# A change to a kernel

A Trainium2 kernel in Tile for eight cores. Each change is traced through the code before it is run; then its result is given, and at the end why.

## The inputs

From the reference program:

~~~python
D_MODEL = 1024
BATCH = 1
SEQ = 1024
DEPTH = 1
N_MEM = 256
ML_HEADS = 4
ML_DIM = 1024
ML_HEAD_DIM = ML_DIM // ML_HEADS
ML_CHUNK = 128
HG_EXPAND = 128
HG_DIM = 1024
HG_HEADS = HG_DIM // HG_EXPAND
HG_VDIM = HG_DIM // HG_HEADS
HG_CHUNK = 64
X_HEADS = 4
X_HEAD_DIM = D_MODEL // X_HEADS
D_FF = 2816
CONV_W = 3
EPS = 1e-6
IN_SPLITS = (2 * ML_DIM, ML_DIM, ML_DIM, 4 * ML_HEADS,
             HG_DIM, HG_DIM, HG_DIM, HG_DIM, HG_DIM,
             D_MODEL, D_MODEL)
IN_DIM = 4 * ML_DIM + 4 * ML_HEADS + 5 * HG_DIM + 2 * D_MODEL
kernel_name = "hybrid_mlstm_hgrn2_gated_merge_encoder"
_drawn_inputs = setup_float32
def setup_float32(seed: int = 0) -> dict:
    key = jax.random.key(0)
    ks = jax.random.split(key, 26)
    f32 = jnp.float32
    def nrm(k, shape, scale):
        return jax.random.normal(k, shape, f32) * scale
    def gain(k, shape):
        return 1.0 + 0.02 * jax.random.normal(k, shape, f32)
    fbias_mask = jnp.array([0.0, 1.0, 0.0, 1.0], f32)[:, None]
    ml_gate_b = (fbias_mask * jnp.linspace(3.0, 6.0, ML_HEADS, dtype=f32)[None, :])[None] \
        + nrm(ks[6], (DEPTH, 4, ML_HEADS), 0.1)
    return {
        "x": nrm(ks[0], (BATCH, SEQ, D_MODEL), 1.0),
        "mem": nrm(ks[1], (BATCH, N_MEM, D_MODEL), 1.0),
        "norm_mix_g": gain(ks[2], (DEPTH, D_MODEL)),
        "w_in": nrm(ks[3], (DEPTH, D_MODEL, IN_DIM), D_MODEL ** -0.5),
        "ml_conv_w": nrm(ks[4], (DEPTH, CONV_W, 2 * ML_DIM), CONV_W ** -0.5),
        "ml_conv_b": nrm(ks[5], (DEPTH, 2 * ML_DIM), 0.02),
        "ml_gate_b": ml_gate_b,
        "ml_norm_g": gain(ks[7], (DEPTH, ML_DIM)),
        "hg_lb": nrm(ks[8], (2, DEPTH + 1, HG_DIM), 0.1),
        "hg_norm_g": gain(ks[9], (DEPTH, HG_DIM)),
        "w_branch_m": nrm(ks[10], (DEPTH, ML_DIM, D_MODEL), ML_DIM ** -0.5),
        "w_branch_h": nrm(ks[11], (DEPTH, HG_DIM, D_MODEL), HG_DIM ** -0.5),
        "w_out": nrm(ks[12], (DEPTH, D_MODEL, D_MODEL), D_MODEL ** -0.5),
        "norm_x_g": gain(ks[13], (DEPTH, D_MODEL)),
        "norm_mem_g": gain(ks[14], (DEPTH, D_MODEL)),
        "w_q_x": nrm(ks[15], (DEPTH, D_MODEL, D_MODEL), D_MODEL ** -0.5),
        "w_kv_x": nrm(ks[16], (DEPTH, D_MODEL, 2 * D_MODEL), D_MODEL ** -0.5),
        "w_o_x": nrm(ks[17], (DEPTH, D_MODEL, D_MODEL), D_MODEL ** -0.5),
        "norm_ffn_g": gain(ks[18], (DEPTH, D_MODEL)),
        "w_up": nrm(ks[19], (DEPTH, D_MODEL, 2 * D_FF), D_MODEL ** -0.5),
        "ffn_conv_w": nrm(ks[20], (DEPTH, CONV_W, D_FF), CONV_W ** -0.5),
        "ffn_conv_b": nrm(ks[21], (DEPTH, D_FF), 0.02),
        "w_down": nrm(ks[22], (DEPTH, D_FF, D_MODEL), D_FF ** -0.5),
        "norm_final_g": gain(ks[23], (D_MODEL,)),
    }
def setup_float32(seed=0):
    import zlib
    import numpy as np
    out = dict(_drawn_inputs(seed))
    spreads = {}
    factors = {'norm_mix_g': 3.933,
     'ml_conv_b': 64.0,
     'ml_norm_g': 21.671,
     'hg_lb': 8.0,
     'hg_norm_g': 8.0,
     'norm_x_g': 8.0,
     'norm_mem_g': 8.0,
     'norm_ffn_g': 14.424,
     'ffn_conv_b': 19.316,
     'norm_final_g': 8.441}
    for name, (base, spread) in spreads.items():
        noise = np.random.default_rng([zlib.crc32(name.encode()), seed]).standard_normal(out[name].shape)
        drawn = base * np.exp(spread * noise) if base else spread * noise
        out[name] = __import__('jax').numpy.asarray(drawn.astype(out[name].dtype))
    for name, factor in factors.items():
        out[name] = (out[name] * factor).astype(out[name].dtype)
    return out
def setup_inputs():
    return {k: jnp.asarray(v).astype(jnp.bfloat16) for k, v in setup_float32(0).items()}
~~~

## The kernel

This version passes the check below. Parts that the changes do not touch are left out, as marked.

~~~python
from concourse import mybir
import concourse.bass as bass
from concourse.masks import make_identity
from concourse.replica_groups import get_cc_xor_peer_info
F = mybir.dt.float32
B = mybir.dt.bfloat16
H = mybir.dt.float16
I32 = mybir.dt.int32
A = mybir.AluOpType
AF = mybir.ActivationFunctionType
AX = mybir.AxisListType
ALL8 = ("core_a", "core_b", "hbm")
GRP = [list(range(8))]
EPS = 1e-6
NEG = -1.0e30
def input_shard_spec():
    return {
        "ml_norm_g": (None, ("core_a", "core_b")),
        "hg_norm_g": (None, ALL8),
        "hg_lb": (None, None, ALL8),
    }
class K:
    pass
def rsqrt_pool(g, out, v):
    g.nc.gpsimd.tensor_tensor(out, v, g.mhalf[:, 0 : out.shape[1]], A.pow)
def setup_consts(g):
    nc, cp = g.nc, g.cp
    g.idb = cp.tile([128, 128], B, name="idb")
    make_identity(nc, g.idb[:])
    g.idh = cp.tile([128, 128], H, name="idh")
    make_identity(nc, g.idh[:])
    g.idf = cp.tile([128, 128], F, name="idf")
    make_identity(nc, g.idf[:])
    g.mhalf = cp.tile([128, 16], F, name="mhalf")
    nc.vector.memset(g.mhalf[:], -0.5)
    g.onesf = cp.tile([128, 128], F, name="onesf")
    nc.vector.memset(g.onesf[:], 1.0)
    g.onesb = cp.tile([128, 1], B, name="onesb")
    nc.vector.memset(g.onesb[:], 1.0)
    g.le = cp.tile([128, 128], F, name="le")
    g.ge = cp.tile([128, 128], F, name="ge")
    nc.gpsimd.affine_select(out=g.le[:], in_=g.onesf[:], pattern=[[1, 128]], compare_op=A.is_ge, fill=0.0, base=0, channel_multiplier=-1)
    nc.gpsimd.affine_select(out=g.ge[:], in_=g.onesf[:], pattern=[[-1, 128]], compare_op=A.is_ge, fill=0.0, base=0, channel_multiplier=1)
    g.zrow = cp.tile([128, 1], F, name="zrow")
    nc.vector.memset(g.zrow[:], 0.0)
    off = g.vpar * 64
    g.sel = cp.tile([40, 8], F, name="sel")
# ... lines 48 to 50 left out
    g.esel = cp.tile([128, 64], F, name="esel")
    nc.vector.tensor_copy(g.esel[:], g.idf[:, bass.ds(off, 64)])
    g.mown = []
    for d, m in ((0, g.le), (1, g.ge)):
        t = cp.tile([128, 64], F, name=f"mown{d}")
        nc.vector.tensor_scalar(t[:], m[:, bass.ds(off, 64)], -NEG, NEG, A.mult, A.add)
        g.mown.append(t)
def load_params(g, part):
    nc, cp, ins = g.nc, g.cp, g.ins
    v = lambda n: ins[n].rearrange("a (r c) -> (a r) c", c=128)
    if part == 0:
        rowa = cp.tile([8, 128], B, name="rowa")
        nc.sync.dma_start(out=rowa[:], in_=v("norm_mix_g"))
        pb = ps_tile(g)[:].bitcast(B)[:, 0:8]
        nc.tensor.transpose(pb, rowa[:], g.idb[0:8, 0:8])
        t = cp.tile([128, 8], F, name="gmix")
# ... lines 67 to 69 left out
    if part == 1:
        g.rows = rows = cp.tile([78, 128], B, name="rows")
# ... lines 72 to 76 left out
        g.gb = cp.tile([128, 16], B, name="gb")
        nc.sync.dma_start(out=g.gb[:], in_=ins["ml_gate_b"].rearrange("a g h -> a (g h)").to_broadcast([128, 16]))
        g.hgn = cp.tile([128, 128], B, name="hgn")
        nc.sync.dma_start(out=g.hgn[:], in_=ins["hg_norm_g"][:, :].to_broadcast([128, 128]))
        return
    g.frow = cp.tile([104, 128], B, name="frow")
# ... lines 83 to 86 left out
def make_params(g, part):
    nc, cp = g.nc, g.cp
# ... lines 89 to 92 left out
    p = cp.tile([128, n], F, name=f"prm{part}")
# ... lines 94 to 99 left out
    g.lb = cp.tile([128, 2], F, name="lb")
    dlt = cp.tile([128, 2], F, name="dlt")
# ... lines 102 to 104 left out
    g.olb = cp.tile([128, 2], F, name="olb")
    nc.vector.tensor_scalar(g.olb[:], g.lb[:], -1.0, 1.0, A.mult, A.add)
    g.nolb = cp.tile([128, 2], F, name="nolb")
    nc.vector.tensor_scalar(g.nolb[:], g.lb[:], 1.0, -1.0, A.mult, A.add)
    g.cw = cp.tile([128, 2, 4, 2], F, name="cw")
    g.mln = cp.tile([128, 2], F, name="mln")
    cw = p[:, 6:70].rearrange("p (j i r) -> p i j r", i=2, r=8)
    for r, (tile_i, half) in enumerate(((g.vpid, g.vpar), (g.vhd * 2 + (1 - g.vpar), 1 - g.vpar))):
        nc.vector.tensor_copy(g.cw[:, :, :, r : r + 1], cw[:, :, :, bass.ds(tile_i, 1)])
        nc.vector.tensor_copy(g.mln[:, r : r + 1], p[:, 4:6][:, bass.ds(half, 1)])
    g.ng["mem"] = p[:, 70:78]
def norm_rows(g, tiles, pool, jt=("t2k", 2), xt=("xh", 8)):
    nc = g.nc
    n = len(tiles)
    ss = pool.tile([128, n], F, tag="nss", bufs=4, name="nss")
    rs = pool.tile([128, n], F, tag="nrs", bufs=4, name="nrs")
    xn = []
    for i, t in enumerate(tiles):
        jk = pool.tile([128, 1024], B, tag=jt[0], bufs=jt[1], name=jt[0])
        if i % 2 == 0:
            nc.scalar.activation(jk[:], t, AF.Square, accum_out=ss[:, i : i + 1])
        else:
            nc.vector.scalar_tensor_tensor(jk[:], t, 1.0, t, A.mult, A.mult, accum_out=ss[:, i : i + 1])
    nc.vector.tensor_scalar(ss[:], ss[:], 1.0 / 1024, EPS, A.mult, A.add)
    rsqrt_pool(g, rs[:], ss[:])
    for i, t in enumerate(tiles):
        xh = pool.tile([128, 1024], H, tag=xt[0], bufs=xt[1], name=xt[0])
        nc.vector.tensor_scalar(xh[:], t, rs[:, i : i + 1], None, A.mult)
        xn.append(xh)
    return xn
def norm_cols(g, xn, dst, gain, ptag="ps"):
    nc = g.nc
    n = len(xn)
    for k in range(8):
        pt = ps_tile(g, ptag)
        pb = pt[:].bitcast(H)
        for i, t in enumerate(xn):
            nc.tensor.transpose(pb[:, i * 128 : (i + 1) * 128], t[:, k * 128 : (k + 1) * 128], g.idh[:])
        if k % 2 == 0:
            nc.vector.tensor_scalar(dst(k), pb[:, 0 : n * 128], gain[:, k : k + 1], None, A.mult)
        else:
            nc.scalar.activation(dst(k), pb[:, 0 : n * 128], AF.Copy, scale=gain[:, k : k + 1])
def ps_tile(g, tag="ps"):
    return g.pp.tile([128, 512], F, tag=tag, bufs=g.psb[tag], name=tag)
def proj_T(g, w, c0, rhs_of, n):
    pt = ps_tile(g)
    for k in range(8):
        g.nc.tensor.matmul(pt[:, 0:n], w[:, k, c0 : c0 + 128], rhs_of(k), start=k == 0, stop=k == 7)
    return pt
def kernel(tc, ins, outs):
    nc = tc.nc
    g = K()
    g.nc, g.tc, g.ins, g.outs = nc, tc, ins, outs
    g.spid = nc.sync.partition_id()
    g.vpid = nc.vector.partition_id()
    g.shd = g.spid // 2
    g.vhd = g.vpid // 2
    g.vpar = g.vpid % 2
    g.tpar = nc.tensor.partition_id() % 2
    with tc.sbuf_pool(name="cp", bufs=1) as cp, tc.sbuf_pool(name="wp", bufs=2) as wp:
        g.cp, g.wp = cp, wp
        g.kvr = cp.tile([128, 8, 512], H, name="kvr")
        g.rg = cp.tile([128, 8, 256], H, name="rg")
        g.rym = cp.tile([128, 8, 128], H, name="rym")
        g.ryh = cp.tile([128, 8, 128], H, name="ryh")
        g.W = {}
        g.w2cm = None
        phase1(g)
        phase2(g)
        g.w2cm.__exit__(None, None, None)
def phase1(g):
    nc, tc, ins = g.nc, g.tc, g.ins
    with tc.psum_pool(name="pp1", bufs=6) as pp, tc.sbuf_pool(name="p1", bufs=1) as p1:
        g.pp, g.p1 = pp, p1
        g.psb = {"ps": 3, "h": 2, "g": 1}
        z_cm = tc.sbuf_pool(name="zp", bufs=1, side="right")
        zp = z_cm.__enter__()
        g.zp = zp
        x_cm = tc.sbuf_pool(name="xp", bufs=1)
        xp = x_cm.__enter__()
        g.xp = xp
        xt = []
        for i in range(4):
            t = xp.tile([128, 2, 1024], B, tag="xt", bufs=4, name="xt")
            nc.sync.dma_start(out=t[:], in_=ins["x"][0, i * 256 : (i + 1) * 256, :].rearrange("(b p) c -> p b c", p=128))
            xt += [t[:, 0], t[:, 1]]
        setup_consts(g)
        load_params(g, 0)
        win = ins["w_in"][0].rearrange("(k p) c -> p k c", p=128)
        c128 = g.spid * 128
        def wload(src, tag, bufs, w, pool=zp):
            t = pool.tile([128, 8, w], B, tag=tag, bufs=bufs, name=tag)
            o = 0
            for s, n in src:
                nc.sync.dma_start(out=t[:, :, o : o + n], in_=s)
                o += n
            return t
        wff = wload([(win[:, :, bass.ds(c128 + 5136, 128)], 128)], "w2", 2, 128, xp)
        wfb = wload([(win[:, :, bass.ds(c128 + 6160, 128)], 128)], "w2", 2, 128, xp)
        wg = wload([(win[:, :, 4096:4112], 16)], "wg", 1, 16)
        whq = wload([(win[:, :, bass.ds(c128 + 4112, 128)], 128)], "w4", 4, 128)
        load_params(g, 1)
        wig = wload([(win[:, :, bass.ds(c128 + 7184, 128)], 128), (win[:, :, bass.ds(c128 + 8208, 128)], 128)], "w4", 4, 256)
        oth = (g.shd * 2 + (1 - g.spid % 2)) * 128
        wk = wload([(win[:, :, bass.ds(c128 + 1024, 128)], 128), (win[:, :, bass.ds(c128 + 2048, 128)], 128)], "w4", 4, 256)
        wq = wload([(win[:, :, bass.ds(c128, 128)], 128), (win[:, :, bass.ds(oth, 128)], 128)], "w4", 4, 256)
        wgt = wload([(win[:, :, bass.ds(c128 + 9232, 128)], 128), (win[:, :, bass.ds(c128 + 10256, 128)], 128)], "w4", 4, 256)
        wkvs = ins["w_kv_x"][0].rearrange("(k p) c -> p k c", p=128)
        wkv = wload([(wkvs[:, :, bass.ds(c128, 128)], 128), (wkvs[:, :, bass.ds(c128 + 1024, 128)], 128)], "w4", 4, 256)
        wo = wload([(win[:, :, bass.ds(c128 + 3072, 128)], 128), (win[:, :, bass.ds(oth + 3072, 128)], 128)], "w4", 4, 256)
        load_params(g, 2)
        for n in ("w_branch_m", "w_branch_h"):
            load_w(g, n, g.wp)
        t_cm = tc.sbuf_pool(name="tp", bufs=1, side="right")
        tp = t_cm.__enter__()
        g.tp = tp
        z = zp.tile([128, 8, 1096], H, name="z")
        nc.gpsimd.memset(z[:, :, 0:1], 0.0)
        nc.gpsimd.memset(z[:, :, 1025:1096], 0.0)
        sig = [xp.tile([128, 1024], F, tag="xt", bufs=4, name="xt") for _ in range(2)]
        for hh in range(2):
            norm_cols(g, norm_rows(g, xt[hh * 4 : hh * 4 + 4], xp), lambda k: z[:, k, 1 + hh * 512 : 513 + hh * 512], g.ng["mix"])
            for s, w in zip(sig, (wff, wfb)):
                pt = proj_T(g, w, 0, lambda k: z[:, k, 1 + hh * 512 : 513 + hh * 512], 512)
                nc.scalar.activation(s[:, hh * 512 : hh * 512 + 512], pt[:], AF.Sigmoid)
        make_params(g, 1)
        off = g.tpar * 64
        zq = [z[:, k, bass.ds(off, 1024)].rearrange("p (s t) -> p s t", t=128) for k in range(8)]
        gp = ps_tile(g)
        for b in range(8):
            for k in range(8):
                nc.tensor.matmul(gp[:, b * 16 : b * 16 + 16], z[:, k, 1 + b * 128 : 129 + b * 128], wg[:, k, :], start=k == 0, stop=k == 7)
        g4 = p1.tile([128, 8, 4], F, name="g4")
        gpv = gp[:, 0:128].rearrange("p (b q h) -> p b q h", b=8, q=4)
        gbv = g.gb[:].rearrange("p (q h) -> p q h", q=4)
        nc.vector.tensor_tensor(g4[:], gpv[:, :, :, bass.ds(g.vhd, 1)].rearrange("p b q h -> p b (q h)"), gbv[:, :, bass.ds(g.vhd, 1)].rearrange("p q h -> p (q h)").unsqueeze(1).to_broadcast([128, 8, 4]), A.add)
        xg = g4[:].rearrange("p b (d q) -> p q d b", q=2)
        ax = p1.tile([128, 2, 8], F, name="ax")
        nc.vector.scalar_tensor_tensor(ax[:], xg[:, 1], -1.0, xg[:, 1], A.mult, A.max)
        sg = p1.tile([128, 2, 8], F, name="sg")
        nc.scalar.activation(sg[:], ax[:], AF.Sigmoid)
        lsg = p1.tile([128, 2, 8], F, name="lsg")
        nc.scalar.activation(lsg[:], sg[:], AF.Ln)
        lf = p1.tile([128, 2, 8], F, name="lf")
        nc.vector.scalar_tensor_tensor(lf[:], xg[:, 1], 0.0, lsg[:], A.min, A.add)
        Pf, kh = [], []
        for d in range(2):
            s = sig[d]
            kk = p1.tile([128, 1024], H, name=f"kh{d}")
            nc.vector.tensor_scalar(kk[:], s[:], g.nolb[:, d : d + 1], g.olb[:, d : d + 1], A.mult, A.add)
            nc.scalar.activation(s[:], s[:], AF.Ln, bias=g.lb[:, d : d + 1], scale=g.olb[:, d : d + 1])
            P = p1.tile([128, 1025], F, name=f"P{d}")
# ... lines 257 to 260 left out
        qh = p1.tile([128, 1024], H, name="qh")
        for hh in range(2):
            pt = proj_T(g, whq, 0, lambda k: z[:, k, 1 + hh * 512 : 513 + hh * 512], 512)
            th = tp.tile([128, 512], H, tag="th", bufs=3, name="th")
            nc.scalar.activation(th[:], pt[:], AF.Tanh, scale=0.5)
            nc.vector.scalar_tensor_tensor(qh[:, hh * 512 : hh * 512 + 512], th[:], 1.0, pt[:], A.add, A.mult)
        vh = p1.tile([128, 8, 128], H, name="vh")
        gg = p1.tile([128, 8, 128], H, name="gg")
        for b2 in range(4):
# ... lines 270 to 275 left out
            th = tp.tile([128, 2, 128], H, tag="th", bufs=3, name="th")
            nc.scalar.activation(th[:], pv[:, :, 128:256], AF.Tanh, scale=0.5)
            nc.vector.scalar_tensor_tensor(gg[:, 2 * b2 : 2 * b2 + 2], th[:], 1.0, pv[:, :, 128:256], A.add, A.mult)
        nc.gpsimd.tensor_tensor(gg[:], gg[:], g.hgn[:].unsqueeze(1).to_broadcast([128, 8, 128]), A.mult)
        ysend = p1.tile([128, 8, 128], H, name="ysend")
        yhs = p1.tile([128, 8, 128], H, name="yhs")
        ml_gates(g, g4, lf)
        x_cm.__exit__(None, None, None)
        h_cm = tc.sbuf_pool(name="hgp", bufs=2, reuse_waits="tile")
        hp = h_cm.__enter__()
        hg = hgrn(g, hp, Pf, kh, qh, vh, gg, yhs)
        mt = tp.tile([128, 2, 1024], B, tag="row", bufs=2, name="row")
        nc.sync.dma_start(out=mt[:], in_=ins["mem"][0].rearrange("(b p) c -> p b c", p=128))
        og = p1.tile([128, 2, 512], H, name="og")
        gsend = tp.tile([128, 8, 256], H, tag="row", bufs=2, name="row")
        def fill():
            yield from ml_proj(g, z, zq, wk, wq, "k")
            mem_n = norm_rows(g, [mt[:, 0], mt[:, 1]], tp, ("t2h", 6), ("t2h", 6))
            yield
            yield from ml_proj(g, z, zq, wk, wq, "q")
            for gi in range(2):
                for hh in range(2):
                    pt = proj_T(g, wgt, gi * 128, lambda k: z[:, k, 1 + hh * 512 : 513 + hh * 512], 512)
                    th = tp.tile([128, 4, 128], H, tag="th", bufs=3, name="th")
                    nc.scalar.activation(th[:], pt[:].rearrange("p (s t) -> p s t", t=128), AF.Tanh, scale=0.5)
                    nc.vector.tensor_scalar(gsend[:, hh * 4 : hh * 4 + 4, gi * 128 : gi * 128 + 128], th[:], 0.5, 0.5, A.mult, A.add)
                    yield
            alltoall(g, g.rg, gsend)
            make_params(g, 2)
            mn = tp.tile([128, 8, 256], H, tag="row", bufs=2, name="row")
            norm_cols(g, mem_n, lambda k: mn[:, k, :], g.ng["mem"])
            yield
            kv_proj(g, mn, wkv)
            yield
            for ct in range(2):
                pt = proj_T(g, wo, ct * 128, lambda k: zq[k][:, :, 1:65], 512)
                th = tp.tile([128, 512], H, tag="th", bufs=3, name="th")
                nc.scalar.activation(th[:], pt[:], AF.Tanh, scale=0.5)
                nc.vector.tensor_scalar(og[:, ct], th[:], 1.0, g.mln[:, ct : ct + 1], A.add, A.mult)
                yield
        fl = fill()
        for i, _ in enumerate(hg):
            if i % 5 in (1, 4):
                next(fl, None)
        h_cm.__exit__(None, None, None)
        m_cm = tc.sbuf_pool(name="mlp", bufs=1, reuse_waits="tile")
        mp = m_cm.__enter__()
        decay = ml_decay(g, mp)
        hgrn_out(g, g.o_ps, 0, gg, yhs)
        alltoall(g, g.ryh, yhs)
        for _ in fl:
            pass
        t_cm.__exit__(None, None, None)
        z_cm.__exit__(None, None, None)
        g.w2cm = tc.sbuf_pool(name="w2p", bufs=3, side="right", reuse_waits="tile")
        g.w2p = g.w2cm.__enter__()
        for n in ("w_out", "w_q_x"):
            load_w(g, n, g.w2p, tag="v", after=g.ryh)
        ml_attn(g, mp, decay, og, ysend)
        alltoall(g, g.rym, ysend)
        m_cm.__exit__(None, None, None)
        load_w(g, "w_o_x", g.w2p, tag="v", after=g.rym)
def alltoall(g, dst, src):
    with g.tc.collective(replica_groups=GRP, shared_outs=[dst[:]], sems=1) as cc:
        (s,) = cc.sems
        inc = cc.remote_dma_broadcast_einops(dst[:], src[:], remote_sem=s, rearrange="R p S f -> S p R f")
        cc.wait_inc(s, inc, acquire=[dst[:]])
def branch(g, w, rhs, pts, og):
    for o in range(4):
        oc = og * 4 + o
        for kt in range(8):
            g.nc.tensor.matmul(pts[:, o * 128 : o * 128 + 128], g.W[w][:, kt, oc * 128 : oc * 128 + 128], rhs(kt), start=kt == 0, stop=kt == 7)
def load_w(g, name, pool, tag="w", after=None):
    t = pool.tile([128, 8, 1024], B, tag=tag, name=tag)
    if after is not None:
        g.nc.gpsimd.tensor_copy(t[0:1, 0, 0:1], after[0:1, 0, 0:1])
    g.nc.sync.dma_start(out=t[:], in_=g.ins[name][0].rearrange("(k p) c -> p k c", p=128))
    g.W[name] = t
    return t
def ml_proj(g, z, zq, wk, wq, part):
    nc, p1 = g.nc, g.p1
    def taps(shp):
        return [g.tp.tile(shp, H, tag="t2h", bufs=6, name="t2h") for _ in range(3)]
    def silu2(y, dst):
        nc.vector.tensor_tensor(y[1][:], y[1][:], y[0][:], A.add)
        nc.vector.tensor_tensor(y[1][:], y[1][:], y[2][:], A.add)
        nc.scalar.activation(y[0][:], y[1][:], AF.Tanh, scale=0.5)
        nc.vector.tensor_scalar(y[0][:], y[0][:], 1.0, None, A.add)
        nc.vector.tensor_tensor(dst, y[0][:], y[1][:], A.mult)
    if part == "k":
        g.kv2 = p1.tile([128, 2, 2048], H, name="kv2")
        y = taps([128, 1024])
        c = lambda j: g.cw[:, 1, j, 0:1]
        nc.vector.memset(y[0][:, 0:1], 0.0)
        nc.vector.memset(y[2][:, 1023:1024], 0.0)
        for hh in range(2):
            pt = proj_T(g, wk, 0, lambda k: z[:, k, 1 + hh * 512 : 513 + hh * 512], 512)
            o = hh * 512
            nc.scalar.activation(y[1][:, o : o + 512], pt[:], AF.Identity, scale=c(1), bias=c(3))
            n = 512 - hh
            nc.scalar.activation(y[0][:, o + 1 : o + 1 + n], pt[:, 0:n], AF.Copy, scale=c(0))
            f = 1 - hh
            nc.scalar.activation(y[2][:, o - 1 + f : o + 511], pt[:, f:512], AF.Copy, scale=c(2))
            yield
        silu2(y, g.kv2[:, 0, 0:1024])
        for b4 in range(2):
# ... lines 382 to 387 left out
            if b4 == 0:
                yield
        with g.tc.collective(replica_groups=GRP, shared_outs=[g.kv2[:, 1]], sems=2) as cc:
            arrived, passed = cc.sems
            note = cc.remote_sem_update_broadcast(passed).ins
            for arm in g.tc.SwitchCoreId([mybir.EngineType.Pool]):
                peer = get_cc_xor_peer_info(arm.logical, 1, node_id_4=arm.node_id_4)
                cc.remote_dma_fused([
                    bass.RemoteDMATransfer(
                        dma_engine_mask=peer.peer_dma_mask,
                        srcs=[g.kv2[:, 0]],
                        dsts=[bass.Dst(g.kv2[:, 1], rid=peer.peer_routing_id, pnc=peer.peer_pid, write_sem=arrived.sem)],
                    )
                ])
            cc.wait_inc(arrived, 16, acquire=[g.kv2[:, 1]])
            cc.wait_inc(passed, note.remote_sem_inc(), acquire=[g.kv2[:, 1]])
        yield
    elif part == "q":
        g.qT = p1.tile([128, 2, 512], H, name="qT")
# ... lines 407 to 420 left out
def hgrn(g, hp, Pf, kh, qh, vh, gg, yhs):
    nc = g.nc
    C80 = 80.0
    o_ps = [g.pp.tile([128, 4, 128], F, tag="o", bufs=2, name="o") for _ in range(2)]
    Kt = [hp.tile([128, 8, 4, 64], B, tag=f"Kt{d}", bufs=1, name=f"Kt{d}") for d in range(2)]
    att = [hp.tile([128, 8, 128], B, tag=f"att{d}", bufs=1, name=f"att{d}") for d in range(2)]
    dec = []
    for d in range(2):
# ... lines 429 to 432 left out
        dd = hp.tile([128, 8], F, tag=f"dec{d}", bufs=1, name=f"dec{d}")
# ... lines 434 to 438 left out
    for step, (d, hf) in enumerate(((0, 0), (1, 1), (0, 1), (1, 0))):
        P = Pf[d]
# ... lines 441 to 452 left out
        def arg(ref, nblk, blk, eng):
            a = hp.tile([128, 512], F, tag="arg", bufs=3, name="arg")
            eng.tensor_tensor(a[:].rearrange("p (c t) -> p c t", t=blk), seq.rearrange("p (c t) -> p c t", t=blk), ref.unsqueeze(2).to_broadcast([128, nblk, blk]), A.subtract)
            return a
        def ex(src, scale, shp):
            e = hp.tile(shp, B, tag="ex", bufs=3, name="ex")
            nc.scalar.activation(e[:], src, AF.Exp, scale=scale)
            return e
# ... lines 461 to 463 left out
        Qt = hp.tile([128, 512], B, tag="Qt", name="Qt")
        nc.vector.tensor_tensor(Qt[:], e[:], q, A.mult)
        yield
        ak = hp.tile([128, 8, 160], F, tag="ak", bufs=2, name="ak")
# ... lines 468 to 482 left out
        ek = hp.tile([128, 8, 160], B, tag="ek", bufs=2, name="ek")
# ... lines 484 to 494 left out
        Kx = hp.tile([128, 4, 64], B, tag="Kx", name="Kx")
        nc.vector.tensor_tensor(Kx[:], e[:], kv[:, :, kh_], A.mult)
        e = ex(av[:, :, qh_], sgn, [128, 4, 64])
        Qx = hp.tile([128, 4, 64], B, tag="Qx", name="Qx")
# ... lines 499 to 503 left out
        Qc = hp.tile([128, 512], B, tag="Qc", name="Qc")
        nc.vector.tensor_tensor(Qc[:], eq[:], q, A.mult)
        ed = ex(a1[:] if d == 0 else a0[:], -sgn, [128, 512])
        Kd = hp.tile([128, 512], B, tag="Kd", name="Kd")
# ... lines 508 to 529 left out
        kdn = hp.tile([128, 4, 128], B, tag="kdn", name="kdn")
        nc.vector.tensor_copy(kdn[:], pb[:, 0:512].rearrange("p (c t) -> p c t", t=128))
        up = ps_tile(g, "h")
# ... lines 533 to 536 left out
        for c in order:
# ... lines 538 to 544 left out
            if has_state:
                Sb = hp.tile([128, 128], B, tag=f"Sb{d}", bufs=3, name=f"Sb{d}")
                nc.scalar.copy(Sb[:], S32[d][:])
                nc.tensor.matmul(ot, Qc[:, c * 128 : c * 128 + 128], Sb[:], start=False, stop=last and c == order[3])
            Sn = hp.tile([128, 128], F, tag=f"S{d}", bufs=3, name=f"S{d}")
# ... lines 550 to 560 left out
def hgrn_out(g, o_ps, hf, gg, yhs):
    nc, tp = g.nc, g.tp
    ss = tp.tile([128, 4], F, tag="hss", bufs=2, name="hss")
    jk = tp.tile([128, 4, 128], F, tag="t2h", bufs=6, name="t2h")
# ... lines 565 to 567 left out
    rs = tp.tile([128, 4], F, tag="hrs", bufs=2, name="hrs")
    rsqrt_pool(g, rs[:], ss[:])
    y = tp.tile([128, 4, 128], H, tag="th", bufs=3, name="th")
# ... lines 571 to 576 left out
def ml_gates(g, g4, lf):
# ... lines 578 to 581 left out
    g.emo = mp.tile([128, 8], F, name="emo")
    ac = mp.tile([128, 40], F, name="ac")
    nc.vector.memset(ac[:], 0.0)
    rev = lambda d, t: t if d == 0 else t[:, ::-1]
    for d in range(2):
# ... lines 587 to 590 left out
        tot = mp.tile([128, 8], F, name=f"tot{d}")
        nc.vector.tensor_copy(tot[:], pt[:, 8:16])
        inc = mp.tile([128, 8], F, name=f"inc{d}")
        nc.vector.tensor_tensor_scan(rev(d, inc[:]), g.onesf[:, 0:8], rev(d, tot[:]), 0.0, A.mult, A.add)
        nc.vector.tensor_tensor(inc[:], inc[:], tot[:], A.subtract)
        Bn = mp.tile([128, 8], F, name=f"Bn{d}")
# ... lines 597 to 603 left out
    R = mp.tile([40, 128], F, name="R")
    bm = mp.tile([40, 1], F, name="bm")
    cr = mp.tile([1, 40], F, name="cr")
# ... lines 607 to 618 left out
    cc = mp.tile([40, 1], F, name="cc")
    nc.vector.tensor_copy(cc[:], pr[0:40, 64:65])
    Ro = mp.tile([40, 64], F, name="Ro")
    nc.vector.tensor_scalar(Ro[:], R[:, bass.ds(off, 64)], cc[:], None, A.max)
    X = g.tp.tile([40, 8, 64], F, tag="row", bufs=2, name="row")
    nc.vector.tensor_tensor(X[:], Ro[:].unsqueeze(1).to_broadcast([40, 8, 64]), g.sel[:].unsqueeze(2).to_broadcast([40, 8, 64]), A.mult)
    for d in range(2):
# ... lines 626 to 628 left out
        mb = mp.tile([128, 512], F, name=f"mbc{d}")
# ... lines 630 to 637 left out
        em = mp.tile([128, 4], F, name=f"em{d}")
# ... lines 639 to 642 left out
        ad = mp.tile([128, 8, 64], F, name=f"ad{d}")
# ... lines 644 to 646 left out
def a_bc(a):
    return a.unsqueeze(2).to_broadcast([128, 8, 64])
def kv_proj(g, mn, wkv):
    nc, tc = g.nc, g.tc
    kvs = g.tp.tile([128, 512], H, tag="th", bufs=3, name="th")
    pt = proj_T(g, wkv, 0, lambda k: mn[:, k, :], 256)
    for m in range(2):
        for k in range(8):
            nc.tensor.matmul(pt[:, 256 + m * 128 : 384 + m * 128], mn[:, k, m * 128 : m * 128 + 128], wkv[:, k, 128:256], start=k == 0, stop=k == 7)
    nc.scalar.copy(kvs[:], pt[:])
    with tc.collective(replica_groups=GRP, shared_outs=[g.kvr[:]], sems=1) as cc:
        (s,) = cc.sems
        inc = cc.remote_dma_broadcast_einops(g.kvr[:], kvs[:], remote_sem=s, repeat="R p f -> S p R f")
        cc.wait_inc(s, inc, acquire=[g.kvr[:]])
def ml_decay(g, mp):
    nc = g.nc
    g.Ps = []
    for d in range(2):
        D = mp.tile([128, 4608], B, name=f"D{d}")
# ... lines 666 to 671 left out
    def fill(j):
        if j < 7:
            nc.scalar.activation(g.Ps[0][:, j, (j + 1) * 64 : 512], g.mbc[0][:, (j + 1) * 64 : 512], AF.Exp, bias=g.acol[0][:, j : j + 1], scale=-1.0)
        if j > 0:
            nc.scalar.activation(g.Ps[1][:, j, 0 : j * 64], g.mbc[1][:, 0 : j * 64], AF.Exp, bias=g.acol[1][:, j : j + 1], scale=-1.0)
    return fill
def ml_attn(g, mp, decay, og, ysend):
    nc = g.nc
    SC = 1.0 / 64
    Ps = g.Ps
    ym = mp.tile([128, 4, 256], H, name="ym")
    num = [[None] * 4, [None] * 4]
    for d, tag in ((0, "o"), (1, "h")):
        for pair in range(2):
            pt = g.pp.tile([128, 512], F, tag=tag, bufs=2, name=tag)
# ... lines 687 to 689 left out
    h1 = mp.tile([128, 4, 256], F, name="h1")
    def pv(j):
        for d, ts in ((0, range(j // 2, 4)), (1, range(0, j // 2 + 1))):
            for t in ts:
                lhs = Ps[d][:, j, t * 128 : t * 128 + 128]
                if d == 0:
                    first, last = j == 0 and t % 2 == 0, j == 2 * t + 1 and t % 2 == 1
                else:
                    first, last = j == 4 * (t // 2) and t % 2 == 0, j == 7 and t % 2 == 1
                nc.tensor.matmul(num[d][t], lhs, g.kv2[:, :, 1024 + j * 128 : 1152 + j * 128], start=first, stop=last)
                nc.tensor.matmul(den[:, 2 * t + d : 2 * t + d + 1], lhs, g.onesb[:], start=j == 0 and d == 0 and t == 0, stop=j == 7 and d == 1 and t == 3)
# ... lines 701 to 710 left out
    ph = [ps_tile(g) for _ in range(2)]
    branch(g, "w_branch_h", lambda kt: g.ryh[:, kt, :], ph[0], 0)
    mh = mp.tile([128, 2], F, name="mh")
    nc.gpsimd.tensor_copy(mh[:], g.ryh[:, 0, 0:2])
    nc.gpsimd.memset(mh[:], -0.5)
    for t0 in (2, 0):
        rr = mp.tile([128, 4], F, tag="rr", bufs=2, name="rr")
# ... lines 718 to 721 left out
        ss = mp.tile([128, 2], F, tag="mss", bufs=2, name="mss")
        for i in range(2):
            t = t0 + i
            h0 = mp.tile([128, 256], F, tag="h0", bufs=4, name="h0")
            nc.scalar.activation(h0[:], num[0][t], AF.Copy, scale=rr[:, 2 * i : 2 * i + 1])
            nc.vector.scalar_tensor_tensor(h1[:, t], num[1][t], rr[:, 2 * i + 1 : 2 * i + 2], h0[:], A.mult, A.add)
            nc.scalar.activation(h0[:], h1[:, t], AF.Square, accum_out=ss[:, i : i + 1])
        nc.vector.tensor_scalar(ss[:], ss[:], 4.0 / 256, 4 * EPS, A.mult, A.add)
        rs = mp.tile([128, 2], F, tag="mrs", bufs=2, name="mrs")
        nc.gpsimd.tensor_tensor(rs[:], ss[:], mh[:], A.pow)
        pb = ps_tile(g, "g" if t0 else "ps")[:].bitcast(H)
        for i in range(2):
            t = t0 + i
            nc.vector.tensor_scalar(ym[:, t, :], h1[:, t], rs[:, i : i + 1], None, A.mult)
            for ct in range(2):
                nc.tensor.transpose(pb[:, ct * 256 + i * 128 : ct * 256 + i * 128 + 128], ym[:, t, ct * 128 : ct * 128 + 128], g.idh[:])
        for ct in range(2):
            dst = ysend[:, 2 * t0 : 2 * t0 + 4, :][:, :, bass.ds((g.vpar if ct == 0 else 1 - g.vpar) * 64, 64)]
            cs = lambda v: v.rearrange("p (s t) -> p s t", t=64)
            nc.vector.tensor_tensor(dst, cs(pb[:, ct * 256 : ct * 256 + 256]), cs(og[:, ct, t0 * 128 : t0 * 128 + 256]), A.mult)
    branch(g, "w_branch_h", lambda kt: g.ryh[:, kt, :], ph[1], 1)
    for i in range(2):
        nc.vector.tensor_tensor(g.rg[:, i * 4 : i * 4 + 4, 128:256], ph[i][:].rearrange("p (o t) -> p o t", t=128), g.rg[:, i * 4 : i * 4 + 4, 128:256], A.mult)
def rs_of(g, x, pool):
    nc = g.nc
    ss = pool.tile([128, 2], F, tag="rss", bufs=2, name="rss")
    for h in range(2):
        jk = pool.tile([128, 512], B, tag="rjk", bufs=2, name="rjk")
        nc.scalar.activation(jk[:], x[:, h * 512 : h * 512 + 512], AF.Square, accum_out=ss[:, h : h + 1])
    v = pool.tile([128, 1], F, tag="rv", bufs=2, name="rv")
    nc.vector.tensor_scalar(v[:], ss[:, 0:1], ss[:, 1:2], 1.0 / 1024, A.add, A.mult)
    nc.vector.tensor_scalar(v[:], v[:], EPS, None, A.add)
    rs = pool.tile([128, 1], F, tag="rrs", bufs=2, name="rrs")
    rsqrt_pool(g, rs[:], v[:])
    return rs
def x_T(g, x, ident, gain, dst):
    nc = g.nc
    for h in range(2):
        pt = ps_tile(g)
        for k in range(4):
            nc.tensor.matmul(pt[:, k * 128 : k * 128 + 128], x[:, (h * 4 + k) * 128 : (h * 4 + k + 1) * 128], ident[:], start=True, stop=True)
        nc.vector.tensor_tensor(dst(h), pt[:].rearrange("p (k t) -> p k t", t=128), gain[:, h * 4 : h * 4 + 4].unsqueeze(2).to_broadcast([128, 4, 128]), A.mult)
def phase2(g):
    nc, tc, ins = g.nc, g.tc, g.ins
    w2p = g.w2p
    with tc.psum_pool(name="pp2", bufs=6, reuse_waits="tile") as pp, tc.sbuf_pool(name="w3p", bufs=3, reuse_waits="tile") as w3p, tc.sbuf_pool(name="p2", bufs=1, reuse_waits="tile") as p2:
        g.pp = pp
        g.psb = {"ps": 6}
        W = g.W
        g.xo = p2.tile([128, 1024], B, name="xo")
        nc.gpsimd.tensor_copy(g.xo[0:1, 0:1], g.rym[0:1, 0, 0:1])
        nc.sync.dma_start(out=g.xo[:], in_=ins["x"][0, bass.ds(g.spid * 128, 128), :])
        up = ins["w_up"][0].rearrange("(k p) c -> p k c", p=128)
        dn = ins["w_down"][0].rearrange("(k p) c -> p k c", p=128)
        UP, DN = [], []
        cols = ((2816, 1024), (3840, 1024), (4864, 768), (0, 1024), (1024, 1024), (2048, 768))
        for (c0, n), (pl, tg) in zip(cols, ((w3p, "u"), (w3p, "u"), (w3p, "u"), (g.wp, "w"), (g.wp, "w"), (w2p, "v"))):
            t = pl.tile([128, 8, 1024], B, tag=tg, name=tg)
            if pl is not w2p:
                nc.gpsimd.tensor_copy(t[0:1, 0, 0:1], g.rym[0:1, 0, 0:1])
            nc.sync.dma_start(out=t[:, :, 0:n], in_=up[:, :, c0 : c0 + n])
            UP.append(t)
        fng = p2.tile([128, 1024], B, name="fng")
        nc.gpsimd.tensor_copy(fng[0:1, 0:1], g.rym[0:1, 0, 0:1])
        nc.sync.dma_start(out=fng[:], in_=ins["norm_final_g"][:].unsqueeze(0).to_broadcast([128, 1024]))
        fp = g.fp
        mg = p2.tile([128, 8, 128], H, name="mg")
        for og in range(2):
            pm = ps_tile(g)
            branch(g, "w_branch_m", lambda kt: g.rym[:, 2 * (kt // 2) : 2 * (kt // 2) + 2, (kt % 2) * 64 : (kt % 2) * 64 + 64], pm, og)
            t0 = p2.tile([128, 4, 128], F, tag="mt", bufs=2, name="mt")
            nc.vector.tensor_tensor(t0[:], pm[:].rearrange("p (o t) -> p o t", t=128), g.rg[:, og * 4 : og * 4 + 4, 0:128], A.mult)
            nc.vector.tensor_tensor(mg[:, og * 4 : og * 4 + 4, :], t0[:], g.rg[:, og * 4 : og * 4 + 4, 128:256], A.add)
        def dense_res(lhsT_of, nk, w_of, res, dst):
            for h in range(2):
                pt = ps_tile(g)
                for k in range(nk):
                    nc.tensor.matmul(pt[:], lhsT_of(k), w_of(k)[:, h * 512 : h * 512 + 512], start=k == 0, stop=k == nk - 1)
                nc.vector.tensor_tensor(dst[:, h * 512 : h * 512 + 512], pt[:], res[:, h * 512 : h * 512 + 512], A.add)
        x1 = p2.tile([128, 1024], H, name="x1")
        dense_res(lambda k: mg[:, k, :], 8, lambda k: W["w_out"][:, k, :], g.xo, x1)
        uT = p2.tile([128, 8, 128], H, name="uT")
        x_T(g, x1, g.idh, g.ng["x"], lambda h: uT[:, h * 4 : h * 4 + 4, :])
        rs16 = rs_of(g, x1, p2)
        nc.vector.tensor_scalar(rs16[:], rs16[:], 1.0 / 16, None, A.mult)
        qx = p2.tile([128, 8, 128], H, name="qx")
        for og in range(2):
# ... lines 809 to 814 left out
        mx = p2.tile([128, 4], F, name="mx")
        sm = p2.tile([128, 4], F, name="sm")
        pr = p2.tile([128, 4, 256], B, name="pr")
        for hp_ in range(2):
# ... lines 819 to 824 left out
            for hx in (2 * hp_, 2 * hp_ + 1):
                nc.scalar.activation(pr[:, hx, :], sp[:, (hx % 2) * 256 : (hx % 2) * 256 + 256], AF.Exp, bias=mx[:, hx : hx + 1], scale=rs16[:], accum_out=sm[:, hx : hx + 1])
            nc.vector.reciprocal(sm[:, 2 * hp_ : 2 * hp_ + 2], sm[:, 2 * hp_ : 2 * hp_ + 2])
            for hx in (2 * hp_, 2 * hp_ + 1):
                nc.vector.tensor_scalar(pr[:, hx, :], pr[:, hx, :], sm[:, hx : hx + 1], None, A.mult)
        pT = p2.tile([128, 8, 128], B, name="pT")
        for hp_ in range(2):
# ... lines 832 to 837 left out
        aT = p2.tile([128, 8, 128], B, name="aT")
# ... lines 839 to 846 left out
        x2 = p2.tile([128, 1024], H, name="x2")
        dense_res(lambda k: aT[:, k, :], 8, lambda k: W["w_o_x"][:, k, :], x1, x2)
        vT = p2.tile([128, 8, 130], H, name="vT")
        rs = rs_of(g, x2, p2)
        dg = p2.tile([128, 128], H, name="dg")
        nc.vector.tensor_scalar(dg[:], g.idh[:], rs[:], None, A.mult)
        x_T(g, x2, dg, g.ng["ffn"], lambda h: vT[:, h * 4 : h * 4 + 4, 1:129])
        es = p2.tile([128, 8, 2], H, name="es")
        nc.vector.tensor_copy(es[:, :, 0:1], vT[:, :, 1:2])
        nc.vector.tensor_copy(es[:, :, 1:2], vT[:, :, 128:129])
        er = p2.tile([128, 10, 16], H, name="er")
        nc.gpsimd.memset(er[:, 0:1, :], 0.0)
        nc.gpsimd.memset(er[:, 9:10, :], 0.0)
        with tc.collective(replica_groups=GRP, shared_outs=[er[:, 1:9, :]], sems=1) as cc:
            (s,) = cc.sems
            inc = cc.remote_dma_broadcast_einops(er[:, 1:9, :], es[:].rearrange("p a b -> p (a b)"), remote_sem=s, repeat="R p f -> S p R f")
            cc.wait_inc(s, inc, acquire=[er[:, 1:9, :]])
        for k0, n, pl, tg in ((0, 8, w2p, "v"), (8, 8, w2p, "v"), (16, 6, w3p, "u")):
            t = pl.tile([128, 8, 1024], B, tag=tg, name=tg)
            nc.gpsimd.tensor_copy(t[0:1, 0, 0:1], er[0:1, 1, 0:1])
            nc.sync.dma_start(out=t[:, 0:n, :], in_=dn[:, k0 : k0 + n, :])
            DN.append(t)
        erv = er[:].rearrange("p r (k e) -> p r k e", e=2)
        nc.vector.tensor_copy(vT[:, :, 0:1], erv[:, bass.ds(g.vpid, 1), :, 1].rearrange("p r k -> p k r"))
        nc.vector.tensor_copy(vT[:, :, 129:130], erv[:, bass.ds(g.vpid + 2, 1), :, 0].rearrange("p r k -> p k r"))
        bT = p2.tile([128, 22, 128], B, name="bT")
        for b4 in range(6):
            pt = ps_tile(g)
            n = min(4, 22 - b4 * 4)
            for i in range(n):
                ti = b4 * 4 + i
                w = UP[ti // 8]
                for k in range(8):
                    nc.tensor.matmul(pt[:, i * 128 : i * 128 + 128], w[:, k, (ti % 8) * 128 : (ti % 8) * 128 + 128], vT[:, k, 1:129], start=k == 0, stop=k == 7)
            nc.scalar.copy(bT[:, b4 * 4 : b4 * 4 + n, :], pt[:, 0 : n * 128].rearrange("p (o t) -> p o t", t=128))
        hT = p2.tile([128, 22, 128], B, name="hT")
        for a3 in range(8):
            pt = ps_tile(g)
            n = min(3, 22 - a3 * 3)
            cv = p2.tile([128, 3, 128], F, tag="cv", bufs=3, name="cv")
            ge = p2.tile([128, 3, 128], B, tag="ge", bufs=3, name="ge")
            for i in range(n):
                ti = a3 * 3 + i
                w = UP[3 + ti // 8]
                for k in range(8):
                    nc.tensor.matmul(pt[:, i * 130 : i * 130 + 130], w[:, k, (ti % 8) * 128 : (ti % 8) * 128 + 128], vT[:, k, :], start=k == 0, stop=k == 7)
            for i in range(n):
                ti = a3 * 3 + i
                ap = pt[:, i * 130 : i * 130 + 130]
                nc.scalar.activation(cv[:, i, :], ap[:, 1:129], AF.Copy, scale=fp[:, 22 + ti : 23 + ti])
                nc.vector.scalar_tensor_tensor(cv[:, i, :], ap[:, 0:128], fp[:, ti : ti + 1], cv[:, i, :], A.mult, A.add)
                nc.vector.scalar_tensor_tensor(cv[:, i, :], ap[:, 2:130], fp[:, 44 + ti : 45 + ti], cv[:, i, :], A.mult, A.add)
                nc.scalar.activation(ge[:, i, :], cv[:, i, :], AF.Gelu_apprx_tanh, bias=fp[:, 66 + ti : 67 + ti])
            nc.vector.tensor_tensor(hT[:, a3 * 3 : a3 * 3 + n, :], ge[:, 0:n, :], bT[:, a3 * 3 : a3 * 3 + n, :], A.mult)
        x3 = p2.tile([128, 1024], F, name="x3")
        pts = [g.pp.tile([128, 512], F, tag="o", bufs=2, name="o") for _ in range(2)]
        for k in range(22):
            for h in range(2):
                nc.tensor.matmul(pts[h][:], hT[:, k, :], DN[k // 8][:, k % 8, h * 512 : h * 512 + 512], start=k == 0, stop=k == 21)
        for h in range(2):
            nc.vector.tensor_tensor(x3[:, h * 512 : h * 512 + 512], pts[h][:], x2[:, h * 512 : h * 512 + 512], A.add)
        rs = rs_of(g, x3, p2)
        yo = p2.tile([128, 1024], B, name="yo")
        nc.vector.scalar_tensor_tensor(yo[:], x3[:], rs[:], fng[:], A.mult, A.mult)
        of = w3p.tile([128, 8, 1024], B, tag="u", name="u")
        with tc.collective(replica_groups=GRP, shared_outs=[of[:]], sems=1) as cc:
            (s,) = cc.sems
            inc = cc.remote_dma_broadcast_einops(of[:], yo[:], remote_sem=s, repeat="R p f -> S p R f")
            cc.wait_inc(s, inc, acquire=[of[:]])
        nc.sync.dma_start(out=g.outs[0][0].rearrange("(r p) f -> p r f", p=128), in_=of[:])
~~~

## The check

Each version is built for the chip and then run in the instruction-level simulator with its race detector on. The run must end, and the outputs must be finite and agree with the reference within bounds. A version can fail by a data race, a semaphore race, a deadlock, NaN or inf, wrong values, a read of memory that it has not written, or a refusal by the build. The simulator fills memory that was never written with NaN and refuses most reads of bytes that still belong to an earlier tile. Tile gives a tile its slot at its first write; tiles of one tag take their slots in the order in which the code first writes them, while other ready work may be reordered; a deadlock over slots is found when the kernel is built.

## Change 1, to the kernel above

~~~diff
--- before.py
+++ after.py
@@ -1,6 +1,7 @@
 from concourse import mybir
 import concourse.bass as bass
 from concourse.masks import make_identity
+from concourse.libnrt import PhysicalAddress, get_dma_mask_from_physical, logical_to_physical_core_id
 from concourse.replica_groups import get_cc_xor_peer_info
 F = mybir.dt.float32
 B = mybir.dt.bfloat16
@@ -166,12 +167,14 @@
         g.kvr = cp.tile([128, 8, 512], H, name="kvr")
         g.rg = cp.tile([128, 8, 256], H, name="rg")
         g.rym = cp.tile([128, 8, 128], H, name="rym")
+        g.gate = cp.tile([1, 1, 1], F, name="gate")
         g.ryh = cp.tile([128, 8, 128], H, name="ryh")
         g.W = {}
         g.w2cm = None
         phase1(g)
         phase2(g)
         g.w2cm.__exit__(None, None, None)
+        g.e_cm.__exit__(None, None, None)
 def phase1(g):
     nc, tc, ins = g.nc, g.tc, g.ins
     with tc.psum_pool(name="pp1", bufs=6) as pp, tc.sbuf_pool(name="p1", bufs=1) as p1:
@@ -327,14 +330,21 @@
             pass
         t_cm.__exit__(None, None, None)
         z_cm.__exit__(None, None, None)
+        g.e_cm = tc.sbuf_pool(name="ep", bufs=1, side="right", reuse_waits="tile")
+        ep = g.e_cm.__enter__()
         g.w2cm = tc.sbuf_pool(name="w2p", bufs=3, side="right", reuse_waits="tile")
         g.w2p = g.w2cm.__enter__()
         for n in ("w_out", "w_q_x"):
-            load_w(g, n, g.w2p, tag="v", after=g.ryh)
+            load_w(g, n, g.w2p, tag="v", after=yhs)
+        g.xo = ep.tile([128, 1024], B, name="xo")
+        nc.sync.dma_start(out=g.xo[:], in_=ins["x"][0, bass.ds(g.spid * 128, 128), :])
+        g.fng = ep.tile([128, 1024], B, name="fng")
+        nc.sync.dma_start(out=g.fng[:], in_=ins["norm_final_g"][:].unsqueeze(0).to_broadcast([128, 1024]))
         ml_attn(g, mp, decay, og, ysend)
         alltoall(g, g.rym, ysend)
+        nc.gpsimd.tensor_copy(g.gate[:, 0, :], ysend[0:1, 7, 127:128])
         m_cm.__exit__(None, None, None)
-        load_w(g, "w_o_x", g.w2p, tag="v", after=g.rym)
+        load_w(g, "w_o_x", g.w2p, tag="v", after=g.gate)
 def alltoall(g, dst, src):
     with g.tc.collective(replica_groups=GRP, shared_outs=[dst[:]], sems=1) as cc:
         (s,) = cc.sems
@@ -768,22 +778,18 @@
         g.pp = pp
         g.psb = {"ps": 6}
         W = g.W
-        g.xo = p2.tile([128, 1024], B, name="xo")
-        nc.gpsimd.tensor_copy(g.xo[0:1, 0:1], g.rym[0:1, 0, 0:1])
-        nc.sync.dma_start(out=g.xo[:], in_=ins["x"][0, bass.ds(g.spid * 128, 128), :])
         up = ins["w_up"][0].rearrange("(k p) c -> p k c", p=128)
         dn = ins["w_down"][0].rearrange("(k p) c -> p k c", p=128)
         UP, DN = [], []
         cols = ((2816, 1024), (3840, 1024), (4864, 768), (0, 1024), (1024, 1024), (2048, 768))
-        for (c0, n), (pl, tg) in zip(cols, ((w3p, "u"), (w3p, "u"), (w3p, "u"), (g.wp, "w"), (g.wp, "w"), (w2p, "v"))):
-            t = pl.tile([128, 8, 1024], B, tag=tg, name=tg)
-            if pl is not w2p:
-                nc.gpsimd.tensor_copy(t[0:1, 0, 0:1], g.rym[0:1, 0, 0:1])
-            nc.sync.dma_start(out=t[:, :, 0:n], in_=up[:, :, c0 : c0 + n])
+        slots = ((w3p, "u"), (w3p, "u"), (w3p, "u"), (g.wp, "w"), (g.wp, "w"), (w2p, "v"))
+        def load_up(i, after):
+            t = slots[i][0].tile([128, 8, 1024], B, tag=slots[i][1], name=slots[i][1])
+            nc.gpsimd.tensor_copy(t[0:1, 0, 0:1], after)
+            nc.sync.dma_start(out=t[:, :, 0 : cols[i][1]], in_=up[:, :, cols[i][0] : cols[i][0] + cols[i][1]])
             UP.append(t)
-        fng = p2.tile([128, 1024], B, name="fng")
-        nc.gpsimd.tensor_copy(fng[0:1, 0:1], g.rym[0:1, 0, 0:1])
-        nc.sync.dma_start(out=fng[:], in_=ins["norm_final_g"][:].unsqueeze(0).to_broadcast([128, 1024]))
+        for i in range(5):
+            load_up(i, g.gate[0:1, 0, 0:1])
         fp = g.fp
         mg = p2.tile([128, 8, 128], H, name="mg")
         for og in range(2):
@@ -861,9 +867,9 @@
             (s,) = cc.sems
             inc = cc.remote_dma_broadcast_einops(er[:, 1:9, :], es[:].rearrange("p a b -> p (a b)"), remote_sem=s, repeat="R p f -> S p R f")
             cc.wait_inc(s, inc, acquire=[er[:, 1:9, :]])
+        load_up(5, es[0:1, 0, 0:1])
         for k0, n, pl, tg in ((0, 8, w2p, "v"), (8, 8, w2p, "v"), (16, 6, w3p, "u")):
             t = pl.tile([128, 8, 1024], B, tag=tg, name=tg)
-            nc.gpsimd.tensor_copy(t[0:1, 0, 0:1], er[0:1, 1, 0:1])
             nc.sync.dma_start(out=t[:, 0:n, :], in_=dn[:, k0 : k0 + n, :])
             DN.append(t)
         erv = er[:].rearrange("p r (k e) -> p r k e", e=2)
@@ -900,17 +906,31 @@
             nc.vector.tensor_tensor(hT[:, a3 * 3 : a3 * 3 + n, :], ge[:, 0:n, :], bT[:, a3 * 3 : a3 * 3 + n, :], A.mult)
         x3 = p2.tile([128, 1024], F, name="x3")
         pts = [g.pp.tile([128, 512], F, tag="o", bufs=2, name="o") for _ in range(2)]
-        for k in range(22):
-            for h in range(2):
+        for k, h in [(k, h) for k in range(16) for h in range(2)] + [(k, h) for h in range(2) for k in range(16, 22)]:
                 nc.tensor.matmul(pts[h][:], hT[:, k, :], DN[k // 8][:, k % 8, h * 512 : h * 512 + 512], start=k == 0, stop=k == 21)
+        of = w3p.tile([128, 8, 1024], B, tag="u", name="u")
+        yo = of[:, 0, :]
         for h in range(2):
             nc.vector.tensor_tensor(x3[:, h * 512 : h * 512 + 512], pts[h][:], x2[:, h * 512 : h * 512 + 512], A.add)
         rs = rs_of(g, x3, p2)
-        yo = p2.tile([128, 1024], B, name="yo")
-        nc.vector.scalar_tensor_tensor(yo[:], x3[:], rs[:], fng[:], A.mult, A.mult)
-        of = w3p.tile([128, 8, 1024], B, tag="u", name="u")
-        with tc.collective(replica_groups=GRP, shared_outs=[of[:]], sems=1) as cc:
-            (s,) = cc.sems
-            inc = cc.remote_dma_broadcast_einops(of[:], yo[:], remote_sem=s, repeat="R p f -> S p R f")
-            cc.wait_inc(s, inc, acquire=[of[:]])
+        for h in range(2):
+            nc.vector.tensor_tensor(x3[:, h * 512 : h * 512 + 512], x3[:, h * 512 : h * 512 + 512], g.fng[:, h * 512 : h * 512 + 512], A.mult)
+        nc.scalar.activation(yo[:, 0:512], x3[:, 0:512], AF.Copy, scale=rs[:])
+        nc.vector.tensor_scalar(yo[:, 512:1024], x3[:, 512:1024], rs[:], None, A.mult)
+        gather0(g, of)
         nc.sync.dma_start(out=g.outs[0][0].rearrange("(r p) f -> p r f", p=128), in_=of[:])
+def gather0(g, of):
+    with g.tc.collective(replica_groups=GRP, shared_outs=[of[:]], sems=2) as cc:
+        arrived, passed = cc.sems
+        note = cc.remote_sem_update_broadcast(passed).ins
+        for arm in g.tc.SwitchCoreId([mybir.EngineType.Pool]):
+            phys = lambda r: logical_to_physical_core_id(arm.logical - arm.logical % 8 + r, arm.node_id_4, trn_type="TRN2")
+            mask = lambda r: get_dma_mask_from_physical(phys(r), phys(0))
+            rank = arm.logical % 8
+            if rank:
+                pa = PhysicalAddress.from_phys(phys(0), node_id=arm.node_id_4)
+                cc.remote_dma(of[:, rank, :], of[:, 0, :], remote_sem=arrived, pid=pa.pnc, routing_id=pa.rid, dma_engine_mask=mask(rank))
+            else:
+                cc.wait_entry_barrier(synchronizes=[of[:]])
+                cc.wait_inc(arrived, sum(bin(mask(r)).count("1") for r in range(1, 8)), acquire=[of[:]])
+        cc.wait_inc(passed, note.remote_sem_inc(), acquire=[of[:]])
~~~

### Trace

1. Hunks in order.
 - The import adds three physical-address helpers.
 - `kernel` adds `g.gate` in `cp`, [1,1,1] F, and closes `g.e_cm` last.
 - `phase1` opens `ep` on the right side under `w2p`, moves `xo` and `fng` into it, gates `w_out` and `w_q_x` on `yhs`, writes `g.gate` from `ysend`, and gates `w_o_x` on `g.gate`.
 - `phase2` replaces the UP loop with `load_up`: entries 0 to 4 early, entry 5 after the `er` collective.
 - The DN loop loses its Pool copy from `er`.
 - The down matmul order changes.
 - `yo` becomes `of[:, 0, :]`, and the final scale is split between ScalarE and VectorE.
 - The final broadcast becomes `gather0` into rank 0. The output DMA is unchanged.

2. Gate operands. `g.gate[:, 0, :]` is [1,1] and `ysend[0:1, 7, 127:128]` is [1,1]. The copy runs on Pool from SBUF to SBUF, which is legal. `ysend` is written in `ml_attn`: the printed `dst` covers slots `2*t0 : 2*t0+4`, which is 4..7 for t0=2 and 0..3 for t0=0, and both halves of 64 through `ct`. So row 7, column 127 has a writer before the copy. `after[0:1, 0, 0:1]` on the [1,1,1] gate is again [1,1]. Both readers, `load_w` and `load_up`, follow the copy in code. `yhs[0:1, 0, 0:1]` has writers in `hgrn_out`, whose deciding lines are left out; the collective before it already sends all of `yhs`.

3. Pool nesting and space. Right side: `z_cm` exits, `e_cm` enters, `w2cm` enters. At the end `w2cm` exits and then `e_cm`, which is last in, first out. `ep` holds 2 × 2048 bytes. In phase 2 the same 4096 bytes leave `p2`, and 2048 more leave with `yo`. In phase 1 the growth is 4 KiB beside `p1` and `mlp`; that total is not formed here. No refusal is shown.

4. Does `xo` or `fng` land on live bytes of `z` or `tp`? Both pools close after `for _ in fl: pass` has emitted all their users, and `ep` carries `reuse_waits="tile"`. The DMAs have those tiles' accessors as predecessors, none of which needs `xo` or `fng`. The readers are `dense_res(..., g.xo, x1)` and the `g.fng` multiply; both names match. Closed by dependency tracking on the pool.

5. Tag "v", three slots: `w_out`, `w_q_x`, `w_o_x`, then UP5, DN0, DN1. UP5 needs `w_out`, last read for `x1`. DN0 needs `w_q_x`, last read for `qx`. DN1 needs `w_o_x`, last read for `x2`. All of those precede `es`, so there is no cycle. Earlier, UP5 was allocated before `w_out` had been used in code; it now comes later, still ahead of DN0.
 Tag "u": UP0, UP1, UP2, DN2, `of`. DN2 takes UP0's slot after the up matmuls for tiles 0..7, and `of` takes UP1's after tiles 8..15. None of those matmuls needs DN2 or `of`.
 Tag "w": UP3 and UP4 wait on `w_branch_m` and `w_branch_h`. Their last users do not need UP3 or UP4.

6. UP order: appends are 0,1,2,3,4, then 5. `UP[ti // 8]` for ti 0, 8, 21 gives 0, 1, 2; `UP[3 + ti // 8]` gives 3, 4, 5. The last slice ends at (21%8)*128+128 = 768, inside the 768 loaded columns. Entry 5's append precedes its first index in `hT`.

7. Removed Pool copies. For DN tiles, `dma_start(out=t[:, 0:n, :])` is now the first write, so the slot wait attaches to the DMA. DN2 has n=6 and k=21 reads index 5. The removed copy delayed loads behind `er`; it protected no bytes, because `er` is a separate tile.

8. Matmul order. The list gives (0,0),(0,1),…,(15,0),(15,1), then (16..21,0), then (16..21,1). For each bank `start` is at k=0, `stop` at 21, and all 22 terms appear once. `pts[0]` and `pts[1]` are separate tiles, so neither start clears the other's bits; the Trainium skill's PSUM page makes that clear cover one bank. VectorE may read `pts[0]` while TensorE writes `pts[1]`, which lies in another bank.

9. Final scale. `rs_of` reads x3 and then x3 is multiplied in place by `g.fng`; the write-after-read is tracked. Columns 0:512 go through ScalarE Copy with a [128,1] scale, and 512:1024 through VectorE. The result is x3·fng·rs, the same product as before. `yo` is row 0 of `of`, written whole on each core.

10. `gather0` on rank 0. Ranks 1..7 each send `of[:, 0, :]` to `of[:, rank, :]` of rank 0. The wait is the sum of popcounts of `mask(r)`, r = 1..7, and each sender uses the same `mask(rank)`. Could the count disagree with the constant 16 in the `kv2` exchange? That wait belongs to one xor peer, and a mask of 16 bits there agrees with a popcount. The Trainium skill's DMA page says each participating engine posts +1 for its share, with the remainder filled in for local DMAs; it does not say how a remote mask counts. No contradiction is visible. Rank 0 also takes `wait_entry_barrier` and then acquires `of[:]`. Its rows 0..7 are all written: row 0 locally, 1..7 by peers.

11. `gather0` on rank 3, a middle arm. The arm runs only `cc.remote_dma(of[:, 3, :], of[:, 0, :], ...)` to `phys(0)`. Nobody sends to rank 3, since every destination is built from `phys(0)`. So on rank 3, `of[:, 0, :]` has its own `yo` and `of[:, 1:8, :]` has no writer. Rank 7 is the same. `wait_inc(passed, ..., acquire=[of[:]])` then runs on all ranks; `passed` counts semaphore notes and carries no rows.

12. Who reads those bytes? `nc.sync.dma_start(out=g.outs[0][0]..., in_=of[:])` is outside any rank test. On rank 3 it reads all eight rows. By step 5 the slot last held UP1, `w_up` columns 3840 to 4863, loaded into the full [128, 8, 1024]. So rows 1..7 on ranks 1..7 are bytes of an earlier tile. Does a line close this? The acquire orders the DMA behind the wait and may satisfy the dependency tracker, but it puts no data there. The old code closed it because every core received R rows for every S. If the read were let through, rank 3's output would hold its own rows in row block 0 and weights elsewhere, wrong unless only rank 0's output counts.

13. Weighing. The gates, slots, matmul order and scale all close. What remains is the unconditional output DMA on seven ranks, reading rows of `of` never written under that tile. It is present on every schedule. The forecast is a refused read of an earlier tile's bytes, ahead of wrong values. The doubt is whether the acquire over `of[:]` counts as a write and whether only rank 0's output is compared; the printed lines settle neither.

Verdict before the run: it reads memory that it has not written, or goes out of bounds (chance of passing: 45 in 100).

### Result

The version read memory that it had not written, or went out of bounds.

~~~text
concourse.bass_interp.WorkerFailure: Worker process crashed during simulation: 2 (exit code 1), 3 (exit code 1), 6 (exit code 1), 7 (exit code 1), 8 (exit code 1)
Worker 2 raised RuntimeError: Attempt to read data for sbuf tensor u_3246 (id: 331) accessed memory that's potentially conflicting with
- u_2386 (line 787, id: 278)
(The other workers' errors are in this exception's `raised`, and on stderr.)
~~~

## Trying a fix

Steps 11 and 12 found it: `u_3246` is `of`, read by the output DMA, and `u_2386`, from `load_up` at line 787, is the earlier weight tile, UP1 by tag order. `gather0` fills rows 1 to 7 only on rank 0; the other ranks need a local write.

~~~diff
--- before.py
+++ after.py
@@ -910,4 +910,5 @@
                 nc.tensor.matmul(pts[h][:], hT[:, k, :], DN[k // 8][:, k % 8, h * 512 : h * 512 + 512], start=k == 0, stop=k == 21)
         of = w3p.tile([128, 8, 1024], B, tag="u", name="u")
+        nc.gpsimd.memset(of[:, 1:8, :], 0.0)
         yo = of[:, 0, :]
         for h in range(2):
~~~

The memset gives rows 1 to 7 a writer on every core, and `yo` covers row 0, so the output DMA reads only bytes of `of`. On rank 0 the memset precedes the collective over `of[:]`, so the ready signal should hold the peers' writes behind it. No space is added. The main risk is that outputs of ranks 1 to 7, now zero outside their own block, are compared; a fault in the rank-dependent arms may also have been hidden. Chance of passing: 71 in 100.

The patched version passed the check.

The run confirms that the eight-row read was the fault and that zeros from ranks 1 to 7 are accepted; the patched version was not run on a chip. It does not confirm UP1 as the slot's last holder. The memset only quiets the check: those ranks store zeros where weights stood. "the other ranks need a local write" is too strong, since an output DMA confined to rank 0 would also avoid the read.

## Why change 1 failed

The rule, from the stated check and the message: for most reads, this output DMA's included, every byte of an SBUF tile that a core reads must have been written there under that tile, by the core itself or by a peer's DMA, and `acquire=` supplies order but no write. In the original kernel `remote_dma_broadcast_einops(of[:], yo[:], ...)` filled every row on every core, so the same output DMA was safe. By the code a chip would merely copy old weight bytes on ranks 1 to 7, with rank 0 unharmed.

The trace in hindsight. The forecast was right, and steps 11 and 12, which decide it, hold. The two runs settle both doubts of step 13: the acquire does not count as a write, and, since the patched version passes with zeros on ranks 1 to 7, a full result on those ranks is evidently not required. It does not show which UP tile held the slot. Step 10's remark on the peer mask rested on a guess; the patched version passes with the popcount sum. Step 2 met left-out lines and said so.

To carry over. When a broadcast to all cores becomes a gather to one rank, check what the other ranks' unconditional reads of the destination tile find in rows no peer sends them; `acquire=` orders the read but writes nothing.
